# A change to a kernel

A Trainium2 kernel in raw Bass. Each change is traced through the code before it is run; then its result is given, and at the end why.

## The inputs

From the reference program:

~~~python
D_MODEL = 2048
BATCH = 1
SEQ = 256
DEPTH = 1
SB_HEADS = 4
SB_HEAD_DIM = 256
SB_WIDTH = SB_HEADS * SB_HEAD_DIM
Q_BLOCK = 128
K_BLOCK = 128
GM_GROUPS = 4
GM_CHUNK = 128
GM_WIDTH = 512
GM_GROUP_DIM = GM_WIDTH // GM_GROUPS
S5_WIDTH = 512
S5_GROUP_DIM = 16
S5_GROUPS = S5_WIDTH // S5_GROUP_DIM
S5_STATE = 64
S5_DT_MIN = 1e-3
S5_DT_MAX = 1e-1
N_BRANCH = 3
MEM_LEN = 256
X_HEADS = 4
X_HEAD_DIM = 128
X_WIDTH = X_HEADS * X_HEAD_DIM
FFN_HIDDEN = ((8 * D_MODEL + 3 * 256 - 1) // (3 * 256)) * 256
RMS_EPS = 1e-6
OFF_Q = SB_WIDTH
OFF_K = OFF_Q + SB_WIDTH
OFF_V = OFF_K + SB_WIDTH
OFF_GM = OFF_V + 2 * GM_WIDTH
OFF_S5 = OFF_GM + S5_WIDTH
N_IN = OFF_S5 + N_BRANCH * D_MODEL
kernel_name = "hybrid_sb_gmlp_s5_gated_block"
~~~

The reference program's inputs, by name, type and shape:

~~~text
x: float32 [1, 256, 2048]
mem: float32 [1, 256, 2048]
mix_pre_gain: float32 [1, 2048]
mix_post_gain: float32 [1, 2048]
w_in: float32 [1, 2048, 10752]
gm_v_gain: float32 [1, 512]
gm_w_s: float32 [1, 4, 128, 128]
gm_b_s: float32 [1, 4, 128]
s5_lam_re: float32 [1, 32, 64]
s5_lam_im: float32 [1, 32, 64]
s5_log_dt: float32 [1, 32]
s5_b_re: float32 [1, 32, 64, 16]
s5_b_im: float32 [1, 32, 64, 16]
s5_c_re: float32 [1, 32, 16, 64]
s5_c_im: float32 [1, 32, 16, 64]
s5_d: float32 [1, 512]
s5_w_glu: float32 [1, 512, 1024]
w_br_a: float32 [1, 1024, 2048]
w_br_b: float32 [1, 512, 2048]
w_br_c: float32 [1, 512, 2048]
w_out: float32 [1, 2048, 2048]
xattn_pre_gain: float32 [1, 2048]
xattn_post_gain: float32 [1, 2048]
mem_gain: float32 [1, 2048]
w_xq: float32 [1, 2048, 512]
w_xkv: float32 [1, 2048, 1024]
w_xo: float32 [1, 512, 2048]
ffn_pre_gain: float32 [1, 2048]
ffn_post_gain: float32 [1, 2048]
w_ffn_in: float32 [1, 2048, 11264]
w_ffn_out: float32 [1, 5632, 2048]
~~~

## The kernel

This version passes the check below. Parts that the changes do not touch are left out, as marked.

~~~python
from contextlib import ExitStack
import math
import concourse.bass as bass
from concourse import mybir
F32 = mybir.dt.float32
F32R = mybir.dt.float32r
BF16 = mybir.dt.bfloat16
ACT = mybir.ActivationFunctionType
ALU = mybir.AluOpType
AX = mybir.AxisListType
P = 128
HALVES = 2
SEQ = P * HALVES
D = 2048
NC = 512
# ... lines 16 to 37 left out
def head_units():
# ... lines 39 to 56 left out
    for i in range(HEADS):
        plain(4)
        blocks = [load(v + done) for done in (6, 7, 6, 5)]
        (b11, _), (b12, _), (b21, _), (b22, _) = blocks
        for k in range(7):
            steps[v + k] = ("pair", k, i, (b11, b12, b21, b22), tuple(landed for _, landed in blocks))
        slots += [b22, b21, b11, b12]
# ... lines 64 to 123 left out
        self.engine, self.sem, self.count, self.offset = engine, sem, 0, 0
# ... lines 125 to 134 left out
def trunk(nc, units, x, x_t, mem, mem_t, columns, gm_ws_t, s5_b_t, s5_c_t, gm_v_gain,
          mix_post_gain, xattn_post_gain, ffn_post_gain, out):
    with ExitStack() as ctx:
# ... lines 138 to 262 left out
        side = ps("side", [P, 4, NC])
        tr = ps("tr", [P, 2, NC])
# ... lines 265 to 269 left out
        def bank(b, h):
            return acc[:, h] if b == 0 else tr[:, h] if b == 3 else side[:, 2 * (b - 1) + h]
        w_landed = [sem(f"w_landed{i}") for i in range(RING)]
        hi_ready, lo_ready, unit_used = sem("hi_ready"), sem("lo_ready"), sem("unit_used")
# ... lines 274 to 294 left out
        qk_staged, qk_blocked, kT_ready, v_staged, qk_turned, z_done, z_ready, l_ready = (
            sem("qk_staged"), sem("qk_blocked"), sem("kT_ready"), sem("v_staged"), sem("qk_turned"), sem("z_done"),
            sem("z_ready"), sem("l_ready"))
        sp_ready, tail_done, lw_ready, w_exp, wz_ready, ya_done, ya_hi, ya_lo = (
            sem("sp_ready"), sem("tail_done"), sem("lw_ready"), sem("w_exp"), sem("wz_ready"),
            sem("ya_done"), sem("ya_hi"), sem("ya_lo"))
# ... lines 301 to 308 left out
        t_ready, p1_copied, u_part, u_done, silu_ready, hb_ready = (
            sem("t_ready"), sem("p1_copied"), sem("u_part"), sem("u_done"), sem("silu_ready"), sem("hb_ready"))
# ... lines 311 to 327 left out
        def _(sp_):
            def load(u, slot, extra=0):
                if not isinstance(u, int) or u >= RING:
                    sp_.wait_ge(lo_ready, u + (extra - (RING - 1)))
# ... lines 332 to 356 left out
            for u, slot, splits in HEAD_LOADS:
                sp_.wait_ge(lo_ready, splits)
# ... lines 359 to 362 left out
            for u, slot, splits in LATE_LOADS:
                sp_.wait_ge(lo_ready, splits)
# ... lines 365 to 370 left out
        def _(pool):
# ... lines 372 to 433 left out
            pool.wait_ge(ya_lo, 4)
# ... lines 435 to 449 left out
                                    h_blk[32 * b:32 * b + 32, :, a].rearrange("p h k c -> p h (k c)")).then_inc(hT_turned, 16)
            spread_blocks(1)
            for i in range(2, 12):
                spread_blocks(i)
            pool.wait_ge(unit_used, S_FO)
            g.dma_start(post_gain3[:], ffn_post_gain[0:1].to_broadcast([P, D])).then_inc(gain_landed, 16)
        @block.scalar
        def _(act):
            own = Chain(act, act_own)
            a_ = nc.scalar
            def r_of(n, h):
                return rstd[:, n, h:h + 1]
            def split(ub, qb, j):
                u = ub + j
                if isinstance(u, int) and u >= U_END:
                    return
                act.wait_ge(w_landed[j % RING], (qb + j // RING + 1) * 16)
                if not isinstance(u, int) or u >= RING:
                    act.wait_ge(unit_used, u - (RING - 1))
                a_.activation(w_hi[:, j % RING], raw[:, j % RING], ACT.Copy).then_inc(hi_ready, 1)
            def split_first(j, need, dst=w_hi):
                act.wait_ge(w_landed[j % RING], ((U_FI - EXTRA) // RING + j // RING + 1) * 16)
                act.wait_ge(unit_used, need)
                a_.activation(dst[:, j % RING], raw[:, j % RING], ACT.Copy).then_inc(hi_ready, 1)
            def split_head(v):
                kind, k, n, slots, landed = HEAD_STEPS[v]
                block = 0 if kind == "plain" else (0, 0, 2, 0, 3, 0, 1)[k]
# ... lines 477 to 483 stand in the diff
                if v >= S_END:
                    return
                kind, k, n, slots, landed = LATE_STEPS[v]
                block = 0 if kind == "plain" else (B11, B11, B12, B11, B22, B21, B11)[k]
                if kind == "plain" or k in (0, 4, 5):
                    act.wait_ge(w_landed[slots[block]], landed[block])
                else:
                    act.wait_ge(t_ready, 4 * n + {1: 1, 2: 2, 3: 3, 6: 4}[k])
                act.wait_ge(unit_used, v - (RING - 1))
                a_.activation(w_hi[:, v % RING], raw[:, slots[block]], ACT.Copy).then_inc(hi_ready, 1)
            def wait_acc(h, g, u_last):
                if h == 0:
                    act.wait_ge(acc0_full, g + 1)
                else:
                    act.wait_ge(unit_used, u_last + 1)
            def take(g, u_last, dst, func, norm=None, b=0):
                for h in range(HALVES):
                    wait_acc(h, g, u_last)
                    src = bank(b, h)
                    d = dst(h)
                    if len(d.shape) == 3:
                        src = src.rearrange("p (b c) -> p b c", c=P)
                    a_.activation(d, src, func, scale=r_of(norm, h) if norm is not None else 1.0).then_inc(acc_taken[h], 1)
            def square(g, u_last, n, col, before, b=0):
                for h in range(HALVES):
                    wait_acc(h, g, u_last)
                    a_.activation(junk[:], bank(b, h), ACT.Square,
# ... lines 511 to 517 left out
            def turn_hi_parts(t, dst, k0, gain=None):
                for b in range(2):
                    act.wait_ge(turned, t + b + 1)
                    if gain is None:
                        last = a_.activation(dst[:, bass.ds(k0 + 2 * b, 2)].rearrange("p k t -> p (k t)"), tr[:, b], ACT.Copy)
                    else:
                        for k in range(2):
                            last = a_.activation(dst[:, bass.ds(k0 + (2 * b + k), 1)].rearrange("p k t -> p (k t)"),
                                                 tr[:, b, k * SEQ:(k + 1) * SEQ], ACT.Copy,
# ... lines 527 to 615 left out
                    a_.activation(proj[:, 24:32], proj[:, 24:32], ACT.Gelu_apprx_tanh).then_inc(gm_gelu, 1)
                if j == 1:
                    act.wait_ge(gm_gelu, 1)
                    for h in range(HALVES):
                        a_.activation(junk[:].rearrange("p (g c) -> p g c", c=P), proj[:, 28:32, h, :], ACT.Square,
                                      accum_out=ss[:, N_GM % 4, h, 0:1]).then_inc(squared, 1)
                        act.wait_ge(squared, h + 1)
                if j == 3:
                    root(N_GM, 1)
            gate_chunks(U_MID, U_MID // RING, G_MID, 11, 1, gelu_step, (1,))
            for j in range(4):
                if j == 1:
                    take(G_GLU, U_GLU + j, lambda h: yc[:, h], ACT.Copy)
                if j == 3:
                    take(G_GLU + 1, U_GLU + j, lambda h: sig_g[:, h], ACT.Sigmoid, None, 3)
                if j == 2:
                    act.wait_ge(xs_ready, 1)
                    a_.activation(X_hi[:].rearrange("p m q t -> p (m q t)"), X_f[:].rearrange("p m q t -> p (m q t)"),
                                  ACT.Copy).then_inc(xs_hi, 1)
                split(U_GLU, U_GLU // RING, j + RING)
            def copy_part(i, c, h, src, splits):
                act.wait_ge(unit_used, U_GATE + HEAD_SPLITS * i + splits)
                a_.activation(part_of(i, c, h), src, ACT.Copy).then_inc(parts_copied, 1)
            def gate_sigmoid(i, c):
                for h in range(HALVES):
                    act.wait_ge(acc_taken[h], G_GATE + 2 * i + c + 1)
                    a_.activation(gates[:, 2 * i + c, h], gates[:, 2 * i + c, h], ACT.Sigmoid, scale=r_of(N_X, h)).then_inc(gate_ready, 1)
# ... lines 643 to 655 stand in the diff
                        own.link(a_.activation(ez[:], z_sb[:], ACT.Abs))
                        own.link(a_.activation(ez[:], ez[:], ACT.Exp, scale=-1.0))
                        a_.activation(lz[:], ez[:], ACT.Ln, bias=1.0).then_inc(l_ready, 1)
                    if j == 14:
                        act.wait_ge(yb_turned, i + 1)
                        a_.activation(ybT_hi[:, bass.ds(i, 1)].rearrange("p k t -> p (k t)"), side[:, 1, SEQ:], ACT.Copy).then_inc(yb_hi, 1)
                    if j == 13:
                        act.wait_ge(lw_ready, i + 1)
                        a_.activation(wz[:], zm[:], ACT.Exp).then_inc(w_exp, 1)
# ... lines 665 to 677 stand in the diff
                    split_head(U_GATE + HEAD_SPLITS * i + j + RING)
            gate_sigmoid(HEADS - 1, 1)
            def branches(i, before):
                ub, qb = i * 8 + U_BR, i * 2 + (U_BR - EXTRA) // RING
                for j in range(8):
                    if j == 1 and before:
                        turn_hi_parts(i * 2 + (T_BR - 2), xT_hi, i * 4 - 4)
                    if j == 2 and not before:
                        turn_hi_parts(T_GLU, ycT_hi, 0)
                    split(ub, qb, j + RING)
            branches(0, False)
            with act.Fori(1, 4) as i:
                branches(i, True)
            preload(1, ACT.Sqrt)
            for n in range(4):
                for j in range(CU):
                    if n == 0 and j == 2:
                        turn_hi_parts(T_BR + 6, xT_hi, 12)
                    if j == 4:
                        act.wait_ge(m_raw_landed, 16)
                        for k in (4 * n, 4 * n + UK):
                            hi_columns(mT_hi, m_raw, k, C_MEM, mT_hi_ready)
                    if j == 5:
                        act.wait_ge(mq_landed, 16)
                        q = slice(n * NC, (n + 1) * NC)
                        own.link(a_.activation(junk[:], mq[:, 0, q], ACT.Square, accum_out=ss[:, N_MEM % 4, 0, n:n + 1]))
                        a_.activation(junk[:], mq[:, 1, q], ACT.Square, accum_out=ss[:, N_MEM % 4, 1, n:n + 1]).then_inc(mq_squared, 1)
# ... lines 705 to 740 left out
            for j in range(CU):
# ... lines 742 to 755 left out
                if j == 7:
                    take(G_MV, U_MV + j, lambda h: v_tok[:, h].rearrange("p a b -> p (a b)"), ACT.Copy, N_MEM)
                    for b in range(2):
                        act.wait_ge(xo_done, b + 1)
                        a_.activation(oT_hi[:, 2 * b:2 * b + 2].rearrange("p a b -> p (a b)"), tr[:, b], ACT.Copy).then_inc(xo_hi, 1)
# ... lines 761 to 769 left out
            def x2_hi_part(h, n):
                if 4 * h + n < 2:
                    act.wait_ge(x2_scaled, n + 1)
                else:
                    act.wait_ge(x2_turned, 4 * h + n + 1)
                    for k in range(4):
                        c = C_FFN + 4 * n + k
                        last = a_.activation(xg[:, h, n, k], tr[:, n % 2, k * P:(k + 1) * P], ACT.Copy, scale=cols[:, c:c + 1])
# ... lines 778 to 832 left out
                                  ACT.Copy).then_inc(s_hi, 1)
                if j < 12:
                    split_first(j + RING, U_FI + j + 1)
                else:
                    split_late(U_FI + j + RING)
            def ffn_in(i):
                for j in range(FI_SPLITS):
                    if j == 12:
                        act.wait_ge(unit_used, body_base(i) + 7)
                        if i == 1:
                            act.wait_ge(acc_taken[1], G_FI + 2)
                        else:
                            act.wait_ge(hb_ready, i - 1)
                        a_.activation(silu_g[:, 0], side[:, 2], ACT.Copy).then_inc(p1_copied, 1)
                    if j == 15:
                        hidden_hi(i)
                    if j == 17:
                        for h in range(HALVES):
                            act.wait_ge(acc_taken[h], i * 2 + (G_FI + 1))
                            a_.activation(silu_g[:, h], silu_g[:, h], ACT.Silu, scale=r_of(N_X2, h)).then_inc(silu_ready, 1)
                    split_late(body_base(i) + j + RING)
            for i in range(1, 11):
                ffn_in(i)
            preload(3, ACT.Sqrt)
            def y3_square(n, h, src):
                act.wait_ge(acc_taken[h], G_FO + n + 1)
                a_.activation(junk[:], src, ACT.Square, accum_out=ss[:, N_Y3 % 4, h, n:n + 1]).then_inc(squared, 1)
# ... lines 860 to 867 stand in the diff
                        act.wait_ge(hT_ready, 11)
                    if k == 3:
                        act.wait_ge(unit_used, S_FO + 64)
                    act.wait_ge(hs_ready, k + 1)
                    a_.activation(H_hi[k][:].rearrange("p m q t -> p (m q t)"), H_f[:].rearrange("p m q t -> p (m q t)"),
                                  ACT.Copy).then_inc(hs_hi, 1)
                if q == 15:
                    hidden_hi(11)
                if q in (45, 101):
                    act.wait_ge(unit_used, S_FO + (39 if pair == 0 else 95))
# ... lines 878 to 885 stand in the diff
            act.wait_ge(y3_part, 1)
            for h in range(HALVES):
                y3_square(3, h, last_sum[:, h])
                a_.activation(rstd[:, N_Y3, h:h + 1], ss[:, N_Y3 % 4, h, 3:4], ACT.Sqrt, scale=1.0 / D,
                              bias=inv[:, N_Y3, h:h + 1]).then_inc(y3_std, 1)
        @block.vector
        def _(dve):
            own = Chain(dve, dve_own)
            v_ = nc.vector
            def split(ub, j):
                u = ub + j
                if isinstance(u, int) and u >= U_END:
                    return
                s = j % RING
                dve.wait_ge(hi_ready, u + 1)
                v_.tensor_tensor(w_lo[:, s], raw[:, s], w_hi[:, s].bitcast(F32), ALU.subtract).then_inc(lo_ready, 1)
            def split_at(slot, v, hi=w_hi, lo=w_lo):
                dve.wait_ge(hi_ready, v + 1)
                v_.tensor_tensor(lo[:, v % RING], raw[:, slot], hi[:, v % RING].bitcast(F32), ALU.subtract).then_inc(lo_ready, 1)
            def split_first(j, hi=w_hi, lo=w_lo):
                split_at(j % RING, U_FI + j, hi, lo)
            def difference(dst, minuend, subtrahend):
                v_.tensor_tensor(raw[:, dst], raw[:, minuend], raw[:, subtrahend], ALU.subtract).then_inc(t_ready, 1)
            def split_head(v):
                kind, k, n, slots, landed = HEAD_STEPS[v]
                if kind == "plain":
                    split_at(slots[0], v)
                    return
                b11, b12, b21, b22 = slots
                if k == 1:
# ... lines 916 to 928 stand in the diff
                    dve.wait_ge(w_landed[b21], landed[2])
                    difference(b11, b21, b11)
                split_at((b11, b11, b21, b11, b22, b11, b12)[k], v)
            def split_late(v):
                if v >= S_END:
                    return
                kind, k, n, slots, landed = LATE_STEPS[v]
                if kind == "plain":
                    split_at(slots[0], v)
                    return
                b11, b12, b22, b21 = slots
                if k == 1:
                    dve.wait_ge(lo_ready, v)
                    dve.wait_ge(w_landed[b12], landed[B12])
                    difference(b11, b12, b11)
                    dve.wait_ge(w_landed[b22], landed[B22])
                    dve.wait_ge(t_ready, 4 * n + 1)
                    difference(b12, b22, b12)
                if k == 2:
                    dve.wait_ge(lo_ready, v)
                    dve.wait_ge(t_ready, 4 * n + 2)
                    difference(b11, b22, b11)
                if k == 5:
                    dve.wait_ge(lo_ready, v - 1)
                    dve.wait_ge(t_ready, 4 * n + 3)
                    dve.wait_ge(w_landed[b21], landed[B21])
                    difference(b11, b21, b11)
                split_at((b11, b11, b12, b11, b22, b21, b11)[k], v)
# ... lines 957 to 961 left out
            def turn_lo_parts(t, dst_hi, dst_lo, k0, gain=None, k0_gain=None):
                for b in range(2):
                    dve.wait_ge(turn_hi, t + b + 1)
                    if gain is None:
                        ks = bass.ds(k0 + 2 * b, 2)
                        last = v_.tensor_tensor(dst_lo[:, ks].rearrange("p k t -> p (k t)"), tr[:, b],
                                                dst_hi[:, ks].rearrange("p k t -> p (k t)").bitcast(F32), ALU.subtract)
                    else:
                        for k in range(2):
                            ks = bass.ds(k0 + (2 * b + k), 1)
                            last = v_.scalar_tensor_tensor(
                                dst_lo[:, ks].rearrange("p k t -> p (k t)"), tr[:, b, k * SEQ:(k + 1) * SEQ],
# ... lines 974 to 1024 left out
            for j in range(2):
# ... lines 1026 to 1035 left out
                v_.tensor_tensor(w_lo[:, j, 1], raw[:, j, 1], w_hi[:, j, 1].bitcast(F32), ALU.subtract).then_inc(lo_ready, 1)
# ... lines 1037 to 1141 left out
            with dve.Fori(0, 4) as i:
# ... lines 1143 to 1151 left out
                for j in range(16):
# ... lines 1153 to 1203 left out
                    if j == 15:
                        dve.wait_ge(s5_y, i + 1)
                        v_.scalar_tensor_tensor(y_sb[:], uT[:], cols[:, bass.ds(i + C_D, 1)], tr[:, 1, 0:SEQ],
# ... lines 1207 to 1224 left out
                if j == 4:
                    dve.wait_ge(rstd_ready, 2)
                    dve.wait_ge(vgain_landed, 16)
                    for h in range(HALVES):
                        pv = proj[:, 28:32, h, :]
                        v_.scalar_tensor_tensor(pv, pv, rstd[:, N_GM, h:h + 1],
                                                       vgain[:].rearrange("p (g c) -> p g c", c=P), ALU.mult, ALU.mult)
                split(U_MID, j + RING)
            for j in range(4):
                if j == 3:
                    for h in range(HALVES):
                        dve.wait_ge(acc_taken[h], G_GATE)
                    v_.tensor_tensor(yc[:], yc[:], sig_g[:], ALU.mult).then_inc(yc_ready, 1)
                if j == 0:
                    own.link(v_.tensor_tensor(x_f[:].rearrange("p k t -> p (k t)"),
                                              xT_hi[:, 0:4].rearrange("p k t -> p (k t)").bitcast(F32),
                                              xT_lo[:, 0:4].rearrange("p k t -> p (k t)").bitcast(F32), ALU.add))
                    a = x_f[:].rearrange("p (q e) (h t) -> p e h q t", e=2, h=2)
                    own.link(v_.tensor_tensor(X_f[:, 0], a[:, 0, 1], a[:, 1, 1], ALU.add))
                    own.link(v_.tensor_tensor(X_f[:, 1], X_f[:, 0], a[:, 0, 0], ALU.subtract))
                    v_.tensor_tensor(X_f[:, 2], a[:, 0, 0], a[:, 0, 1], ALU.subtract)
                    v_.tensor_tensor(X_f[:, 3], a[:, 1, 0], X_f[:, 1], ALU.subtract).then_inc(xs_ready, 1)
                split(U_GLU, j + RING)
            def head(i, more):
                base, g = U_GATE + HEAD_SPLITS * i, G_GATE + 2 * i
                for j in range(HEAD_SPLITS):
                    if j == 0 and i == 0:
# ... lines 1252 to 1264 stand in the diff
                        v_.tensor_tensor(sp[:, 0:P], sp[:, 0:P], lt[:], ALU.mult)
                        v_.tensor_tensor(sp[:, SEQ:], sp[:, SEQ:], lt[:], ALU.mult).then_inc(sp_ready, 1)
                    if j == 8:
                        dve.wait_ge(mixed_done, i + 1)
                        v_.scalar_tensor_tensor(yb[:], side[:, 1, 0:SEQ].rearrange("p (h c) -> p h c", h=2),
                                                cols[:, bass.ds(i + C_BS, 1)],
                                                proj[:, bass.ds(i + 24, 1)].rearrange("p o h c -> p (o h) c"),
                                                ALU.add, ALU.mult).then_inc(yb_ready, 1)
                    if j == 12:
                        dve.wait_ge(tail_done, i + 1)
                        v_.tensor_tensor(zm[:], zm[:], side[:, 3, 0:384], ALU.subtract).then_inc(lw_ready, 1)
                    if j == 16:
                        dve.wait_ge(yb_hi, i + 1)
                        k1 = bass.ds(i, 1)
                        v_.tensor_tensor(ybT_lo[:, k1].rearrange("p k t -> p (k t)"), side[:, 1, SEQ:],
                                         ybT_hi[:, k1].rearrange("p k t -> p (k t)").bitcast(F32), ALU.subtract).then_inc(yb_lo, 1)
                    if j == 14:
                        dve.wait_ge(w_exp, i + 1)
                        v_.tensor_tensor(wz[:, 0:P], wz[:, 0:P], lt[:], ALU.mult)
                        v_.tensor_tensor(wz[:, SEQ:], wz[:, SEQ:], lt[:], ALU.mult).then_inc(wz_ready, 1)
                    if j == 18:
                        dve.wait_ge(ya_hi, i + 1)
                        k2 = bass.ds(i * 2, 2)
                        v_.tensor_tensor(yaT_lo[:, k2].rearrange("p k t -> p (k t)"), side[:, 2],
                                         yaT_hi[:, k2].rearrange("p k t -> p (k t)").bitcast(F32), ALU.subtract).then_inc(ya_lo, 1)
                    if j in (13, 18):
                        c = (13, 18).index(j)
                        for h in range(HALVES):
                            if h == 0:
                                dve.wait_ge(acc0_full, g + c + 1)
                            else:
                                dve.wait_ge(unit_used, base + j + c)
                            dve.wait_ge(parts_copied, 4 * i + 4)
                            v_.tensor_tensor(gates[:, 2 * i + c, h], bank(3 * c, h), part_of(i, c, h), ALU.add).then_inc(acc_taken[h], 1)
                    split_head(base + j + RING)
            for i in range(HEADS):
                head(i, i < HEADS - 1)
            def branches(i, before):
                ub = i * 8 + U_BR
                for j in range(8):
                    if j == 1 and before:
                        turn_lo_parts(i * 2 + (T_BR - 2), xT_hi, xT_lo, i * 4 - 4)
                    if j == 2 and not before:
                        turn_lo_parts(T_GLU, ycT_hi, ycT_lo, 0)
                    if j in (3, 5, 7):
                        br = (j - 3) // 2
                        for h in range(HALVES):
                            wait_acc(h, i * 3 + (G_BR + br), ub + j)
                            if br == 0 and h == 0:
                                dve.wait_ge(gate_ready, 4 * HEADS)
                            gate = gates[:, bass.ds(i + 4 * br, 1), h].rearrange("p o n -> p (o n)")
                            if br == 0:
# ... lines 1317 to 1366 left out
            for j in range(CU):
# ... lines 1368 to 1385 left out
                if j == 7:
                    for b in range(2):
                        dve.wait_ge(xo_hi, b + 1)
                        v_.tensor_tensor(oT_lo[:, 2 * b:2 * b + 2].rearrange("p a b -> p (a b)"), tr[:, b],
# ... lines 1390 to 1406 left out
            def x2_scale(h, n):
                dve.wait_ge(x2_turned, 4 * h + n + 1)
                gains = cols[:, C_FFN + 4 * n:C_FFN + 4 * n + 4].unsqueeze(2).to_broadcast([P, 4, P])
                v_.tensor_tensor(xg[:, h, n], tr[:, n % 2].rearrange("p (k t) -> p k t", k=4), gains, ALU.mult).then_inc(x2_scaled, 1)
# ... lines 1411 to 1415 left out
            for j in range(4, 8):
                dve.wait_ge(hi_ready, U_XO + j + 1)
                v_.tensor_tensor(w_lo2[:, j % RING], raw[:, j % RING], w_hi2[:, j % RING].bitcast(F32),
                                 ALU.subtract).then_inc(lo_ready, 1)
# ... lines 1420 to 1503 left out
            def sum_p6(m, first, second):
                dve.wait_ge(p1_copied, m)
                v_.tensor_tensor(second, tr[:, 1], first, ALU.add).then_inc(u_part, 1)
            def sums_p7_p5(m, second, third):
                dve.wait_ge(u_part, 3 * m - 2)
                v_.tensor_tensor(third, tr[:, 0], second, ALU.add).then_inc(u_part, 1)
# ... lines 1510 to 1544 left out
            def hidden_sums(k):
                own.link(v_.tensor_tensor(h_f[k // 3][:].rearrange("p k t -> p (k t)"),
                                          hT_hi[:, 4 * k:4 * k + 4].rearrange("p k t -> p (k t)").bitcast(F32),
                                          hT_lo[:, 4 * k:4 * k + 4].rearrange("p k t -> p (k t)").bitcast(F32), ALU.add))
                v = h_f[k // 3][:].rearrange("p (q e) (h t) -> p e h q t", e=2, h=2)
                own.link(v_.tensor_tensor(H_f[:, 0], v[:, 0, 1], v[:, 1, 1], ALU.add))
                own.link(v_.tensor_tensor(H_f[:, 1], H_f[:, 0], v[:, 0, 0], ALU.subtract))
                v_.tensor_tensor(H_f[:, 2], v[:, 0, 0], v[:, 0, 1], ALU.subtract)
                v_.tensor_tensor(H_f[:, 3], v[:, 1, 0], H_f[:, 1], ALU.subtract).then_inc(hs_ready, 1)
            def hidden_sums_lo(k):
                dve.wait_ge(hs_hi, k + 1)
                v_.tensor_tensor(H_lo[k][:].rearrange("p m q t -> p (m q t)"), H_f[:].rearrange("p m q t -> p (m q t)"),
                                 H_hi[k][:].rearrange("p m q t -> p (m q t)").bitcast(F32), ALU.subtract).then_inc(hs_lo, 1)
            def y3_part_of(n, h):
                return yg3[:, h, n * NC:(n + 1) * NC]
            def y3_sum(n, h, ready):
                dve.wait_ge(unit_used, ready)
                v_.tensor_tensor(y3_part_of(n, h), bank(n % 2, h), y3_part_of(n, h), ALU.add).then_inc(acc_taken[h], 1)
            def y3_gained(n):
                dve.wait_ge(gain_landed, 48)
                for h in range(HALVES):
                    dve.wait_ge(squared, 34 + 2 * n + h + 1)
                    v_.tensor_tensor(y3_part_of(n, h), y3_part_of(n, h), post_gain3[:, n * NC:(n + 1) * NC], ALU.mult)
            for q in range(FO_SPLITS + FO_LAST):
                pair = q // FO_SPLITS
                n0, m = 2 * pair, 11 + pair
                if q == 0:
                    up_sum(10, 0)
                    up_sum(10, 1)
                if q == 1:
# ... lines 1575 to 1584 stand in the diff
                    dve.wait_ge(unit_used, S_FO + (42 if pair == 0 else 98))
                    sum_p6(m, y3_part_of(n0, 0), y3_part_of(n0 + 1, 0))
                if q in (47, 103):
                    sums_p7_p5(m, y3_part_of(n0 + 1, 0), y3_part_of(n0, 1))
                if q in (48, 104):
                    sum_p5(m, y3_part_of(n0, 1), y3_part_of(n0 + 1, 1))
                if q in (49, 105):
                    dve.wait_ge(u_done, m)
                    for h in range(HALVES):
                        y3_sum(n0, h, S_FO + q)
                if q == 53:
                    for h in range(HALVES):
                        y3_sum(1, h, S_FO + q)
                if q in (76, 87, 107):
                    y3_gained({76: 0, 87: 1, 107: 2}[q])
                if q == 108:
                    own.link(v_.tensor_reduce(inv[:, N_Y3], ss[:, N_Y3 % 4, :, 0:3], AX.X, ALU.add))
                    v_.tensor_scalar(inv[:, N_Y3], inv[:, N_Y3], 1.0 / D, EPS, ALU.mult, ALU.add).then_inc(y3_part, 1)
                split_late(S_FO + q + RING)
            for h in range(HALVES):
                if h == 0:
                    dve.wait_ge(acc0_full, G_FI + 14)
                else:
                    dve.wait_ge(unit_used, S_END)
                v_.tensor_tensor(last_sum[:, h], bank(1, h), y3_part_of(3, h), ALU.add).then_inc(acc_taken[h], 1)
                dve.wait_ge(acc_taken[h], G_FO + 4)
                own.link(v_.tensor_tensor(yg3[:, h, 3 * NC:], last_sum[:, h], post_gain3[:, 3 * NC:], ALU.mult))
# ... lines 1612 to 1618 left out
        def _(pe):
            def chunk(ub, j0, g, units, hi, lo, side_step=None, first=True, last=True, k0=0, b=0, lag=1):
                for j in range(units):
                    s = (j0 + j) % RING
                    pe.wait_ge(lo_ready, ub + (j0 + j + 1))
# ... lines 1624 to 1638 left out
            def pair_product(v, dst, hi, lo, begin, end, skip=False):
                pe.wait_ge(lo_ready, v + 1)
# ... lines 1641 to 1651 left out
            def plain_units(v, count, b, hi, lo, kt0, begins=(None, None), last=False, full=False, skip=False):
                for j in range(count):
                    pe.wait_ge(lo_ready, v + j + 1)
# ... lines 1655 to 1669 left out
            def turn(t, src):
                for b in range(2):
                    if not isinstance(t, int) or t + b >= 2:
                        pe.wait_ge(turn_lo, t + (b - 1))
                    for k in range(2):
                        for h in range(HALVES):
                            c = (2 * b + k) * P
                            tt = pe.transpose(tr[:, b, k * SEQ + h * P:k * SEQ + (h + 1) * P], src[:, h, c:c + P], ident[:])
# ... lines 1678 to 1681 left out
            for kt in range(2 * UK):
# ... lines 1683 to 1685 left out
                else:
                    pe.wait_ge(xT_lo_ready, j + 1)
                    pe.wait_ge(lo_ready, j + 1)
# ... lines 1689 to 1699 left out
                chunk(U_PRE, CU * c, G_PRE + c, CU, xT_hi, xT_lo, b=3 - 3 * (c % 2), lag=2 if c else 0)
            with pe.Fori(0, 4) as i:
                def s5_step(j):
                    if j == 0:
                        pe.wait_ge(s5_staged, i + 1)
                        for h in range(HALVES):
                            tt = pe.transpose(side[:, 0, h * P:(h + 1) * P], u_st[:, h], ident[:])
                        tt.then_inc(s5_turned, 1)
                    if j == 2:
                        pe.wait_ge(s5_uT, i + 1)
                        for r in range(2):
                            for q in range(4):
                                rws = slice(32 * q, 32 * q + 32)
                                mm = pe.matmul(side[:, q, r * SEQ:(r + 1) * SEQ], B_st[rws, r], uT[rws, :], start=True, stop=True)
                        mm.then_inc(s5_bu, 1)
                    if j == 15:
                        pe.wait_ge(s5_x, i + 1)
                        for r, part in enumerate((m1, v_im)):
                            for q in range(4):
                                rws = slice(32 * q, 32 * q + 32)
                                mm = pe.matmul(tr[rws, 1, 0:SEQ], Cp[:, r, rws], part[:, q], start=(r == 0), stop=(r == 1))
                        mm.then_inc(s5_y, 1)
                for c in range(2):
                    chunk(i * 16 + U_PROJ, CU * c, i * 2 + (G_PROJ + c), CU, xT_hi, xT_lo, s5_step)
            chunk(U_MID, 0, G_MID, CU, xT_hi, xT_lo, b=1, lag=0)
            pe.wait_ge(gT_ready, 4)
            for c in range(2):
# ... lines 1727 to 1733 stand in the diff
                            pe.matmul(side[:, 2, 0:SEQ].rearrange("p (h b c) -> p h b c", h=2, b=4), kT[:, dc, 0:P],
                                      qkT[:, :, 0, dc].rearrange("p b h c -> p h b c"), start=(dc == 0), stop=(dc == 1))
                        for dc in range(2):
                            mm = pe.matmul(side[:, 2, SEQ:SEQ + P].rearrange("p (b c) -> p b c", b=4), kT[:, dc, P:],
                                           qkT[:, :, 0, dc, 1], start=(dc == 0), stop=(dc == 1))
                        mm.then_inc(z_done, 1)
                    if j == 7:
                        pe.wait_ge(wsT_ready, i + 1)
                        for c in range(2):
                            mm = pe.matmul(side[:, 1, c * P:(1 + c) * P], wsT[:],
                                           proj[:, bass.ds(i + 28, 1), c].rearrange("p o c -> p (o c)"), start=True, stop=True)
                        mm.then_inc(mixed_done, 1)
                    if j == 11:
                        pe.wait_ge(sp_ready, i + 1)
                        pe.matmul(side[:, 3, 0:SEQ], gt[:], sp[:, 0:SEQ], start=True, stop=False)
                        pe.matmul(side[:, 3, P:SEQ], ones[:], sp[:, SEQ:], start=False, stop=True)
                        pe.matmul(side[:, 3, SEQ:SEQ + P], gt[:], sp[:, SEQ:], start=True, stop=True).then_inc(tail_done, 1)
                    if j == 13:
                        pe.wait_ge(yb_ready, i + 1)
                        for h in range(HALVES):
                            tt = pe.transpose(side[:, 1, SEQ + h * P:SEQ + (h + 1) * P], yb[:, h], ident[:])
                        tt.then_inc(yb_turned, 1)
                    if j == 16:
                        pe.wait_ge(wz_ready, i + 1)
                        pe.wait_ge(v_staged, i + 1)
                        for dc in range(2):
                            pe.matmul(side[:, 2, dc * SEQ:(dc + 1) * SEQ], v_st[:, dc, 0], wz[:, 0:SEQ], start=True, stop=False)
                            mm = pe.matmul(side[:, 2, dc * SEQ + P:(dc + 1) * SEQ], v_st[:, dc, 1], wz[:, SEQ:], start=False, stop=True)
                        mm.then_inc(ya_done, 1)
                v, g = U_GATE + HEAD_SPLITS * i, G_GATE + 2 * i
                for j in range(4):
                    plain_units(v + j, 1, 0, xT_hi, xT_lo, 4 + UK * j, (g - 1, g - 1) if j == 0 else (None, None))
                    head_step(j)
                if i == 0:
                    pe.wait_ge(xs_lo, 1)
                for h in range(HALVES):
                    pe.wait_ge(acc_taken[h], g)
                pair_product(v + 4, tr[:, 1], *block_of(xT_hi, xT_lo, 0, 0, 0), True, True, True)
                pair_product(v + 5, tr[:, 0], *sum_of(X_hi, X_lo, 0), True, True, True)
                pair_product(v + 6, acc[:, 0], *block_of(xT_hi, xT_lo, 0, 1, 0), False, False)
                pe.wait_ge(parts_copied, 4 * i + 1)
                pair_product(v + 7, tr[:, 1], *sum_of(X_hi, X_lo, 1), False, True, True)
                head_step(7)
                pe.wait_ge(parts_copied, 4 * i + 2)
                pair_product(v + 8, tr[:, 0], *sum_of(X_hi, X_lo, 3), False, True, True)
                pair_product(v + 9, acc[:, 1], *block_of(xT_hi, xT_lo, 0, 1, 1), False, False)
                pe.wait_ge(parts_copied, 4 * i + 3)
                pair_product(v + 10, tr[:, 1], *sum_of(X_hi, X_lo, 2), False, True, True)
                for j in range(2):
                    plain_units(v + 11 + j, 1, 0, xT_hi, xT_lo, 12 + UK * j, last=(j == 1), full=True)
                    head_step(11 + j)
                pe.wait_ge(parts_copied, 4 * i + 4)
                for j in range(6):
# ... lines 1787 to 1803 left out
            pe.wait_ge(ya_lo, 4)
# ... lines 1805 to 1862 left out
            for b in range(2):
                for m in range(2):
                    pe.wait_ge(acc_taken[m], G_MV + 1)
                    for pair in range(2):
                        mm = pe.matmul(tr[:, b, pair * SEQ:(pair + 1) * SEQ], v_tok[:, m, 2 * b + pair], pT[:, 2 * b + pair, m],
# ... lines 1868 to 1873 left out
            def x2_turn(h, n):
# ... lines 1875 to 1879 left out
                for k in range(4):
                    c = n * NC + k * P
                    tt = pe.transpose(tr[:, n % 2, k * P:(k + 1) * P], xres[:, h, c:c + P], ident[:])
# ... lines 1883 to 1893 left out
            for h in range(HALVES):
                for j in range(4, 8):
                    if h == 0:
                        pe.wait_ge(lo_ready, U_XO + j + 1)
# ... lines 1898 to 1907 left out
            for h in range(HALVES):
                pe.wait_ge(acc_taken[h], G_FI)
                for j in range(CU):
                    if h == 0:
                        pe.wait_ge(lo_ready, U_FI + j + 1)
# ... lines 1913 to 1925 left out
            def pair_products(v, hi, lo, g, s_hi_, s_lo_, x12_free, first, last):
                pair_product(v, side[:, 2], *block_of(hi, lo, g, 0, 0), first, last)
                pair_product(v + 1, side[:, 3], *sum_of(s_hi_, s_lo_, 0), first, last)
                pair_product(v + 2, tr[:, 0], *sum_of(s_hi_, s_lo_, 2), first, last)
                pair_product(v + 3, tr[:, 1], *sum_of(s_hi_, s_lo_, 1), first, last)
# ... lines 1931 to 1976 left out
            for h in range(HALVES):
                tok = slice(h * P, (h + 1) * P)
                for j in range(4):
                    v = S_FO + 105 + j
                    if h == 0:
                        pe.wait_ge(lo_ready, v + 1)
# ... lines 1983 to 1991 left out
def kernel(**inputs):
# ... lines 1993 to 2009 left out
    for i in range(HEADS):
        left, right = gate[2 * i:2 * i + 2]
        b11, b12, b22, b21 = blocks_of(left, right, 0)
        order += [left[2:6], b11, b12, b21, b22, left[6:], right[2:]]
# ... lines 2014 to 2062 left out
~~~

## The check

Each version is built for the chip and then run in the instruction-level simulator with its race detector on. The run must end, and the outputs must be finite and agree with the reference within bounds. A version can fail by a data race, a semaphore race, a deadlock, NaN or inf, wrong values, a read of memory that it has not written, or a refusal by the build. The simulator fills memory that was never written with NaN and refuses most reads of bytes that still belong to an earlier tile. The race detector takes semaphore waits and drains, with what follows from them, as order. Queue order serves between TensorE's matmuls and transposes, except in the row-tile case below; on another engine it does not order a compute instruction's write after an earlier compute instruction's read, whatever the distance. It also counts as data races, when nothing orders them, two engines on one PSUM bank and 32-partition quadrant, reads included; two matmuls from different row tiles of one tiling mode into one bank and quadrant; and two Pool instructions in which different Q7 cores both read or both write the same 16 partitions, the cores being counted from each operand's start partition. A wait on an engine's compute instruction covers its earlier compute instructions. Most reads of SBUF or PSUM bytes last written under another tensor's name are refused, padding included.

## Change 1, to the kernel above

~~~diff
--- before.py
+++ after.py
@@ -477,7 +477,7 @@
                 if kind == "plain" or k in (0, 2, 4):
                     act.wait_ge(w_landed[slots[block]], landed[block])
                 else:
-                    act.wait_ge(t_ready, 4 * n + {1: 1, 3: 3, 5: 4, 6: 2}[k])
+                    act.wait_ge(t_ready, 4 * n + {1: 1, 3: 2, 5: 4, 6: 3}[k])
                 act.wait_ge(unit_used, v - (RING - 1))
                 a_.activation(w_hi[:, v % RING], raw[:, slots[block]], ACT.Copy).then_inc(hi_ready, 1)
             def split_late(v):
@@ -643,13 +643,13 @@
             act.wait_ge(yc_ready, 1)
             for i in range(HEADS):
                 for j in range(HEAD_SPLITS):
-                    if j == 1:
-                        if i:
-                            gate_sigmoid(i - 1, 1)
+                    if j == 1 and i:
+                        gate_sigmoid(i - 1, 1)
+                    if j == 0:
                         act.wait_ge(qk_turned, i * 256 + 256)
                         a_.activation(kT[:].rearrange("p d (h b c) -> p (d h) b c", h=2, b=4),
                                       qkT[:, :, 1].rearrange("p b d h c -> p (d h) b c"), ACT.Copy).then_inc(kT_ready, 1)
-                    if j == 4:
+                    if j == 2:
                         act.wait_ge(z_done, i + 1)
                         a_.activation(z_sb[:], side[:, 2, 0:384], ACT.Copy, scale=HDIM ** -0.5).then_inc(z_ready, 1)
                         act.wait_ge(z_ready, i + 1)
@@ -665,13 +665,13 @@
                     if j == 17:
                         act.wait_ge(ya_done, i + 1)
                         a_.activation(yaT_hi[:, bass.ds(i * 2, 2)].rearrange("p k t -> p (k t)"), side[:, 2], ACT.Copy).then_inc(ya_hi, 1)
+                    if j == 4:
+                        copy_part(i, 0, 0, tr[:, 1], 5)
                     if j == 5:
-                        copy_part(i, 0, 0, tr[:, 1], 5)
-                    if j == 6:
                         copy_part(i, 1, 1, tr[:, 0], 6)
-                    if j == 8:
+                    if j == 7:
                         copy_part(i, 1, 0, tr[:, 1], 8)
-                    if j == 11:
+                    if j == 10:
                         copy_part(i, 0, 1, tr[:, 1], 11)
                     if j == 15:
                         gate_sigmoid(i, 0)
@@ -860,8 +860,8 @@
                 act.wait_ge(squared, 34 + 2 * n + h + 1)
             for q in range(FO_SPLITS + FO_LAST):
                 pair = q // FO_SPLITS
-                if q in (4, 7, 21, 64):
-                    k = (4, 7, 21, 64).index(q)
+                if q in (4, 7, 21, 66):
+                    k = (4, 7, 21, 66).index(q)
                     if k == 1:
                         act.wait_ge(h_blocked, 11)
                     if k == 2:
@@ -878,8 +878,8 @@
                     act.wait_ge(hs_ready, 3 + pair)
                     act.wait_ge(hs_lo, 3 + pair)
                     a_.activation(yg3[:, 0, 2 * pair * NC:(2 * pair + 1) * NC], side[:, 2], ACT.Copy).then_inc(p1_copied, 1)
-                if q in (51, 57, 107):
-                    n = {51: 0, 57: 1, 107: 2}[q]
+                if q in (51, 61, 107):
+                    n = {51: 0, 61: 1, 107: 2}[q]
                     for h in range(HALVES):
                         y3_square(n, h, yg3[:, h, n * NC:(n + 1) * NC])
                 split_late(S_FO + q + RING)
@@ -916,13 +916,13 @@
                     dve.wait_ge(lo_ready, v)
                     dve.wait_ge(w_landed[b12], landed[1])
                     difference(b11, b12, b11)
+                if k == 2:
+                    dve.wait_ge(lo_ready, v)
                     dve.wait_ge(w_landed[b22], landed[3])
+                    difference(b11, b22, b11)
+                if k == 3:
                     dve.wait_ge(t_ready, 4 * n + 1)
                     difference(b12, b22, b12)
-                if k == 2:
-                    dve.wait_ge(lo_ready, v)
-                    dve.wait_ge(t_ready, 4 * n + 2)
-                    difference(b11, b22, b11)
                 if k == 4:
                     dve.wait_ge(lo_ready, v)
                     dve.wait_ge(t_ready, 4 * n + 3)
@@ -1252,13 +1252,13 @@
                         dve.wait_ge(xs_hi, 1)
                         v_.tensor_tensor(X_lo[:].rearrange("p m q t -> p (m q t)"), X_f[:].rearrange("p m q t -> p (m q t)"),
                                          X_hi[:].rearrange("p m q t -> p (m q t)").bitcast(F32), ALU.subtract).then_inc(xs_lo, 1)
-                    if j == 1 and more:
+                    if j == 8 and more:
                         dve.wait_ge(qk_turned, i * 256 + 256)
                         qk_to_blocks(qk_blk, i + 1)
                     if j == 3:
                         dve.wait_ge(ws_landed, i * 16 + 16)
                         v_.tensor_tensor(wsT[:], ws_st[:], le[:], ALU.mult).then_inc(wsT_ready, 1)
-                    if j == 6:
+                    if j == 7:
                         dve.wait_ge(l_ready, i + 1)
                         own.link(v_.scalar_tensor_tensor(sp[:], z_sb[:], 0.0, lz[:], ALU.max, ALU.add))
                         own.link(v_.tensor_tensor(zm[:], z_sb[:], sp[:], ALU.subtract))
@@ -1575,10 +1575,10 @@
                     hidden_product(10)
                 if q == 2:
                     hidden_turn(11)
-                if q in (3, 5, 20, 61):
-                    hidden_sums((3, 5, 20, 61).index(q))
-                if q in (4, 7, 21, 65):
-                    hidden_sums_lo((4, 7, 21, 65).index(q))
+                if q in (3, 5, 20, 63):
+                    hidden_sums((3, 5, 20, 63).index(q))
+                if q in (4, 7, 21, 67):
+                    hidden_sums_lo((4, 7, 21, 67).index(q))
                 if q == 19:
                     hidden_lo(11)
                 if q in (46, 102):
@@ -1727,7 +1727,7 @@
                 chunk(U_GLU, 2 * c, G_GLU + c, 2, gT_hi, gT_lo, b=3 * c, lag=2)
             for i in range(HEADS):
                 def head_step(j):
-                    if j == 3:
+                    if j == 1:
                         pe.wait_ge(qk_turned, i * 256 + 256)
                         pe.wait_ge(kT_ready, i + 1)
                         for dc in range(2):
~~~

### Trace

1. The hunks, in order.
- ACT `split_head`: `t_ready` for k=3 changes from 3 to 2, and for k=6 from 2 to 3.
- ACT head loop: the kT copy moves from j=1 (after `gate_sigmoid(i-1, 1)`) to j=0. The z copy moves from j=4 to j=2.
- ACT `copy_part`: steps 5, 6, 8, 11 become 4, 5, 7, 10 (banks tr[:,0], tr[:,1], semaphore `parts_copied`).
- ACT output loop: the H_hi copy for k=3 moves from q=64 to 66. The square for n=1 moves from 57 to 61.
- DVE `split_head`: T = b22-b11 is made at k=2 as the second difference, and b12 = b22-b12 at k=3 as the third.
- DVE head: `qk_to_blocks` moves from j=1 to 8, and the sp/zm block from j=6 to 7.
- DVE output loop: sums for k=3 move from 61 to 63, and their low part from 65 to 67.
- PE: the z matmuls into side[:, 2, 0:384] move from head step 3 to head step 1.

2. Differences, with v the unit of each k. At k=1, b11 = b12-b11 gives t_ready 4n+1. At k=2 DVE waits `lo_ready, v`, so the k=1 split has finished reading b11, and its subtraction came after the ACT copy through hi_ready. Then b11 = b22-b11 gives 4n+2. The dropped `t_ready, 4n+2` wait guarded nothing more, because that lo_ready value also covers the first difference. b22 is waited for on `landed[3]` here.

3. At k=3, `t_ready, 4n+1` covers the k=1 read of b12, and b12 = b22-b12 gives 4n+3. At k=4, lo_ready covers the k=3 split of b11, and b11 = b21-b11 gives 4n+4. ACT waits 1, 2, 4, 3 for k=1, 3, 5, 6, which match T1, the new second, the fourth and the third difference. b22 is last read by the k=4 split, and its slot is released at v+5. The values are unchanged and this hunk holds.

4. Constants. `branches` has 8 units and advances qb by 2, so RING is 4. A head has 4+7+2+6 = 19 units, so HEAD_SPLITS is 19. At ACT step j, the preceding split waited unit_used >= base+j.

5. Part copies. At j=4 the copy waits base+5, and splits through base+7 are already queued, so PE can run unit 4. At j=5, 7 and 10 the waits are base+6, base+8 and base+11, with splits through base+8, base+10 and base+13 issued. PE waits parts_copied 4i+1, +2, +3 before units 7, 8 and 10. DVE has no later requirement that blocks these splits, so could the earlier placement hang? No: every needed split precedes its copy.

6. z on ACT at j=2 waits `z_done, i+1`, now posted after unit 1. Splits through base+5 are issued, so PE reaches it. z_sb and lz from head i-1 were read by DVE before lw_ready, which ACT waited for at j=13 of that head. This closes.

7. kT at j=0 overwrites data that PE read for z of head i-1. ACT has waited z_done for that head, so the write is ordered. `qk_to_blocks` for i+1 at j=8 of head i precedes ACT's j=0 wait of head i+1, and all splits DVE needs to get there were issued by ACT in head i. The Pool side is left out; no cycle shows in the printed lines.

8. PE z matmuls write side[:, 2]. Who used that bank last? For head i-1, PE wrote ya at step 16, ACT read it at j=17 (`yaT_hi`), and DVE read it at j=18: `v_.tensor_tensor(yaT_lo..., side[:, 2], ...).then_inc(ya_lo, 1)`. The new writer needs to follow that DVE read.

9. Take i=1, with base0 = B and base1 = B+19. DVE at j=18 of head 0 does the ya_lo subtraction, then the gate addition for c=1, then `split_head(B+22)`, which brings lo_ready to B+23 = base1+4. The old z position at step 3 came after unit base1+3, whose `lo_ready, v + j + 1` wait is base1+4, so the read was covered. The new position at step 1 comes after unit base1+1, with lo_ready >= base1+2 = B+21. That increment is the split of unit B+20, made by DVE at j=16. The j=18 read is not covered.

10. Could kT_ready carry the order? Formerly the kT copy followed `gate_sigmoid(i - 1, 1)`, which waits acc_taken >= G_GATE+2(i-1)+2, an increment posted by DVE at j=18 after the ya_lo read. Now the copy is at j=0 and gate_sigmoid at j=1, so kT_ready reaches only ACT's earlier waits. The last ones are ya_done at j=17 and, at j=18, the load and unit_used waits of unit base1+3. None can require lo_ready of base1+4, since that split itself follows the ACT copy of unit base1+3. ACT's own read is covered; DVE's is not.

11. Other PE waits before z of head 1: the begin pair (g-1, g-1) names the c=0 take of head 0, posted at DVE j=13. The `acc_taken[h], g` wait, which would cover j=18, stands after head step 3, before unit v+4. `qk_turned` for head 1 needs DVE's blocks from j=8 of head 0. Pool's own waits are left out, but its transfers concern qk_blk and qkT, and its printed `ya_lo, 4` wait comes only after all heads. PE's last six-unit loop is partly left out; to close this it would need a ya_lo wait.

12. The consequence: PE may write side bank 2 in all four quadrants while DVE still reads it for yaT_lo. The Trainium skill's PSUM page states that a TensorE write and a VectorE access on the same bank and quadrant must be guarded by a semaphore, whatever the addresses. Here the columns overlap as well, 0:384 against 0:512.

13. Output loop. y3_sum for n=1 is at q=53, its square at 61 and its gain at 87, which is ordered. The k=3 sums at 63, high part at 66 and low part at 67 keep their order. By the `hs_ready, 3 + pair` pattern the user of H[3] is in the second pair; its exact unit is left out, and analogy with k=2 at q=21 (+56 = 77) leaves room.

14. The difference reordering, part copies and output shifts hold. The fault is the z matmul at head step 1, which loses both orders after the DVE read of side[:, 2]. It is met first at head 1 and exists on every schedule that the detector analyses, unless an unseen wait restores it. The forecast is a data race on that PSUM bank.

Verdict before the run: it fails with a data race (chance of passing: 13 in 100).

### Result

The version failed with a data race.

~~~text
PsumBankConflict: PSUM bank conflict (core 0): PE WRITE(side) and the earlier DVE READ(side) both use PSUM bank 4, partitions 0-31, and nothing orders them: the earlier instruction is DVE instruction #447 and engine PE is only synchronized with DVE instructions through #445.
Prior Instruction I-4325 : DVE TensorTensor wait:S[ya_hi]>=1 out=[dt.float32r@yaT_lo_58_set:[[2048, 128], [1, 512]]] in=[dt.float32@side_set+1024:[[2048, 128], [1, 512]], dt.float32@yaT_hi_57_set:[[2048, 128], [1, 512]]] op=AluOpType.subtract  update:S[ya_lo]++1
Current Instruction I-7555 :  PE Matmult wait:S[kT_ready]>=2 out=[dt.float32@side_set+1024:[[2048, 128], [1, 256]]] in=[dt.float32@qkT_100_set:[[1024, 128], [32, 2], [256, 4], [1, 32]], dt.float32@kT_101_set:[[512, 128], [1, 128]]] start_tensor_calc=True stop_tensor_calc=False tile_size=(128, 128) tile_position=(0, 0) 
~~~

## Trying a fix

Step 9 found it: DVE #447 is head 0's `yaT_lo` subtraction at j=18, reading bank 4 (`side[:, 2]`); PE, synchronized only through #445, starts head 1's z matmul on `kT_ready` 2. A repair needs `ya_lo` at least i before z; later z placement would undo the move.

~~~diff
--- before.py
+++ after.py
@@ -1731,4 +1731,6 @@
                         pe.wait_ge(qk_turned, i * 256 + 256)
                         pe.wait_ge(kT_ready, i + 1)
+                        if i:
+                            pe.wait_ge(ya_lo, i)
                         for dc in range(2):
                             pe.matmul(side[:, 2, 0:SEQ].rearrange("p (h b c) -> p h b c", h=2, b=4), kT[:, dc, 0:P],
~~~

The subtraction posts `ya_lo` i at j=18 of head i-1, so PE cannot write the bank before that read ends. DVE gets there with splits needing only units of head i-1, and `ya_hi` follows its `ya_done`, so no cycle appears. Later increments follow the counted ones on DVE, so the wait brings no semaphore race. The remaining risk is a second fault among the other moves, likely only where lines are left out. Chance of passing: 87 in 100.

The patched version passed the check.

The run confirms that head 1's z matmul now follows the `yaT_lo` read and that no second fault shows; the patched version was not run on a chip. The patch cures the fault and keeps every move, giving up the overlap of z with that read. "A repair needs `ya_lo`" is too strong: running `gate_sigmoid(i - 1, 1)` before the kT copy again would carry DVE's later `acc_taken` through `kT_ready`.

## Why change 1 failed

The rule is in the message and in the Trainium skill's PSUM page: two engines on one bank and quadrant need a semaphore between them. Before the change two waits protected the read by accident, neither made for it: PE's on `lo_ready` and ACT's on `acc_taken`. A chip is exposed too: an overlap raises `PSUM_COLLISION` with mostly wrong read data, and a late read takes z values. How often was not run.

The trace in hindsight. The forecast was right, and steps 9 and 10 decided it. Step 9 holds, and so does the conclusion of step 10, but step 10's list of ACT's last waits before the kT copy omits the `qk_turned` wait at j=0, which step 11 takes up. The failing run settles step 11's doubt: no unseen wait restored the order. Step 11's "it would need a ya_lo wait" is too strong: any wait that reaches the subtraction or a later DVE compute instruction would have served. Step 3's slot release, step 7's Pool side and step 13's unit for the k=3 sums rested on left-out lines or analogy. The patched version keeps those parts as they are and passed the check, though no run tested them alone. The trace named no second fault, and none appeared.

To carry over. When an access to a shared PSUM bank, or a copy that hands off to it, moves earlier, recount what its waits cover at the new place, directly and through a third engine. One chain of waits that reaches the other engine's last access is enough.
